# Token-major projection of V for the first two dilation groups, written straight to the attention value buffer, with the transpose path kept only for the third group

A Trainium2 kernel in raw Bass, reviewed for correctness before it was run.

## The reference

~~~python
import jax, jax.numpy as jnp
from jax import lax
import numpy as np
D_MODEL = 1024
BATCH = 1
SEQ = 1024
DEPTH = 1
HG_HEADS = 8
HG_KEY = 128
HG_VAL = D_MODEL // HG_HEADS
HG_FDIM = HG_HEADS * HG_KEY
HG_VDIM = HG_HEADS * HG_VAL
HG_CHUNK = 64
ATT_GROUPS = ((128, 1), (512, 4), (2048, 16))
N_GROUPS = 3
ATT_HEADS = 8
ATT_HEAD_DIM = 64
ATT_DIM = ATT_HEADS * ATT_HEAD_DIM
ROPE_THETA = 10000.0
N_BRANCH = 2
NORM_EPS = 1e-6
IN_SIZES = (HG_FDIM, HG_FDIM, HG_VDIM, HG_VDIM, 3 * N_GROUPS * ATT_DIM, ATT_DIM, N_BRANCH * D_MODEL)
IN_COLS = HG_FDIM * 2 + HG_VDIM * 2 + 3 * N_GROUPS * ATT_DIM + ATT_DIM + N_BRANCH * D_MODEL
IN_SPLITS = (HG_FDIM, 2 * HG_FDIM, 2 * HG_FDIM + HG_VDIM, 2 * HG_FDIM + 2 * HG_VDIM,
             2 * HG_FDIM + 2 * HG_VDIM + 3 * N_GROUPS * ATT_DIM,
             2 * HG_FDIM + 2 * HG_VDIM + 3 * N_GROUPS * ATT_DIM + ATT_DIM)
kernel_name = "hybrid_hgrn2_dilated_attn_gated_merge"
def rmsnorm(x, w):
    xf = x.astype(jnp.float32)
    y = xf * lax.rsqrt(jnp.mean(xf * xf, axis=-1, keepdims=True) + NORM_EPS)
    return (y * w.astype(jnp.float32)).astype(x.dtype)
def rope_tables(positions, dim):
    inv_freq = ROPE_THETA ** (-jnp.arange(0, dim, 2, dtype=jnp.float32) / dim)
    ang = positions.astype(jnp.float32)[..., None] * inv_freq
    return jnp.cos(ang), jnp.sin(ang)
def apply_rope(t, cos, sin):
    c = cos[:, :, None, None, :]
    s = sin[:, :, None, None, :]
    t1, t2 = jnp.split(t, 2, axis=-1)
    return jnp.concatenate([t1 * c - t2 * s, t2 * c + t1 * s], axis=-1)
def hgrn2_chunked(q, k, logf, v):
    B, S, H, K = q.shape
    V = v.shape[-1]
    C = HG_CHUNK
    nC = S // C
    def chunks(t):
        return t.reshape(B, nC, C, H, t.shape[-1]).transpose(1, 0, 3, 2, 4)
    causal = jnp.tril(jnp.ones((C, C), dtype=bool))
    def step(state, xs):
        qc, kc, gc, vc = xs
        b = jnp.cumsum(gc, axis=2)
        diff = b[:, :, :, None, :] - b[:, :, None, :, :]
        decay = jnp.exp(jnp.where(causal[:, :, None], diff, -jnp.inf))
        scores = jnp.einsum('bhtk,bhtsk,bhsk->bhts', qc, decay, kc)
        o = (jnp.einsum('bhts,bhsv->bhtv', scores, vc)
             + jnp.einsum('bhtk,bhkv->bhtv', qc * jnp.exp(b), state))
        b_last = b[:, :, -1:, :]
        state = (jnp.exp(b_last)[:, :, 0, :, None] * state
                 + jnp.einsum('bhsk,bhsv->bhkv', kc * jnp.exp(b_last - b), vc))
        return state, o
    s0 = jnp.zeros((B, H, K, V), jnp.float32)
    _, o = lax.scan(step, s0, (chunks(q), chunks(k), chunks(logf), chunks(v)))
    return o.transpose(1, 0, 3, 2, 4).reshape(B, S, H, V)
def dilated_window_attention(q, k, v, window, dilation):
    B, S, H, E = q.shape
    n = window // dilation
    M = S // dilation
    nblk = -(-M // n)
    Mp = nblk * n
    def to_residue(t):
        t = t.reshape(B, M, dilation, H, E).transpose(0, 2, 3, 1, 4)
        return jnp.pad(t, ((0, 0), (0, 0), (0, 0), (0, Mp - M), (0, 0)))
    def key_blocks(t):
        t = jnp.pad(t, ((0, 0), (0, 0), (0, 0), (n, 0), (0, 0))).reshape(B, dilation, H, nblk + 1, n, E)
        return jnp.concatenate([t[:, :, :, :-1], t[:, :, :, 1:]], axis=-2)
    qb = to_residue(q).reshape(B, dilation, H, nblk, n, E)
    kb = key_blocks(to_residue(k))
    vb = key_blocks(to_residue(v))
    s = jnp.einsum('brhcqe,brhcke->brhcqk', qb, kb) * (E ** -0.5)
    i = jnp.arange(n)[:, None]
    j = jnp.arange(2 * n)[None, :]
    dist = i + n - j
    c = jnp.arange(nblk)[:, None, None]
    valid = (dist >= 0) & (dist <= n) & (c * n - n + j >= 0)
    s = jnp.where(valid, s, -jnp.inf)
    m = jnp.max(s, axis=-1)
    p = jnp.exp(s - m[..., None])
    l = jnp.sum(p, axis=-1)
    o = jnp.einsum('brhcqk,brhcke->brhcqe', p, vb)
    def back(t):
        rest = t.shape[5:]
        t = t.reshape(B, dilation, H, Mp, *rest)[:, :, :, :M]
        t = jnp.moveaxis(t, 3, 1)
        return t.reshape(B, S, H, *rest)
    return back(o), back(m), back(l)
def hybrid_layer(x, cos, sin, norm_w, w_in, lb, hgrn_norm_w, w_branch_a, w_branch_b, w_out):
    B, S, _ = x.shape
    h = rmsnorm(x, norm_w)
    z = h @ w_in
    hq, hf, hi, hg, aqkv, ag, gates = jnp.split(z, IN_SPLITS, axis=-1)
    f = lb + (1.0 - lb) * jax.nn.sigmoid(hf.astype(jnp.float32))
    shp = (B, S, HG_HEADS, HG_KEY)
    q_a = jax.nn.silu(hq.astype(jnp.float32)).reshape(shp)
    o_a = hgrn2_chunked(q_a, (1.0 - f).reshape(shp), jnp.log(f).reshape(shp),
                        hi.astype(jnp.float32).reshape(B, S, HG_HEADS, HG_VAL))
    o_a = rmsnorm(o_a, hgrn_norm_w) * jax.nn.silu(hg.astype(jnp.float32)).reshape(B, S, HG_HEADS, HG_VAL)
    y_a = o_a.reshape(B, S, HG_VDIM).astype(x.dtype) @ w_branch_a
    aqkv = aqkv.astype(jnp.float32).reshape(B, S, 3, N_GROUPS, ATT_HEADS, ATT_HEAD_DIM)
    q_b = apply_rope(aqkv[:, :, 0], cos, sin)
    k_b = apply_rope(aqkv[:, :, 1], cos, sin)
    v_b = aqkv[:, :, 2]
    outs, maxes, dens = [], [], []
    for g, (window, dilation) in enumerate(ATT_GROUPS):
        o_g, m_g, l_g = dilated_window_attention(q_b[:, :, g], k_b[:, :, g], v_b[:, :, g], window, dilation)
        outs.append(o_g)
        maxes.append(m_g)
        dens.append(l_g)
    ms = jnp.stack(maxes)
    wts = jnp.exp(ms - jnp.max(ms, axis=0))
    den = jnp.sum(wts * jnp.stack(dens), axis=0)
    num = jnp.sum(wts[..., None] * jnp.stack(outs), axis=0)
    o_b = (num / den[..., None]).reshape(B, S, ATT_DIM) * jax.nn.silu(ag.astype(jnp.float32))
    y_b = o_b.astype(x.dtype) @ w_branch_b
    g_a, g_b = jnp.split(jax.nn.sigmoid(gates), N_BRANCH, axis=-1)
    merged = g_a * y_a + g_b * y_b
    return x + merged @ w_out
def setup_inputs(seed: int = 0) -> dict:
    key = jax.random.key(seed)
    ks = jax.random.split(key, 12)
    x = jax.random.normal(ks[0], (BATCH, SEQ, D_MODEL), jnp.float32)
    offsets = jax.random.randint(ks[1], (BATCH, 1), 0, 4096, dtype=jnp.int32)
    positions = offsets + jnp.arange(SEQ, dtype=jnp.int32)[None, :]
    norm_w = 1.0 + 0.02 * jax.random.normal(ks[2], (DEPTH, D_MODEL), jnp.float32)
    w_in = jax.random.normal(ks[3], (DEPTH, D_MODEL, IN_COLS), jnp.float32) * D_MODEL ** -0.5
    lb_logits = 0.5 * jax.random.normal(ks[4], (DEPTH + 1, HG_FDIM), jnp.float32)
    hgrn_norm_w = 1.0 + 0.02 * jax.random.normal(ks[5], (DEPTH, HG_VAL), jnp.float32)
    w_branch_a = jax.random.normal(ks[6], (DEPTH, HG_VDIM, D_MODEL), jnp.float32) * HG_VDIM ** -0.5
    w_branch_b = jax.random.normal(ks[7], (DEPTH, ATT_DIM, D_MODEL), jnp.float32) * ATT_DIM ** -0.5
    w_out = jax.random.normal(ks[8], (DEPTH, D_MODEL, D_MODEL), jnp.float32) * D_MODEL ** -0.5
    final_norm_w = 1.0 + 0.02 * jax.random.normal(ks[9], (D_MODEL,), jnp.float32)
    return {"x": x, "positions": positions, "norm_w": norm_w, "w_in": w_in, "lb_logits": lb_logits,
            "hgrn_norm_w": hgrn_norm_w, "w_branch_a": w_branch_a, "w_branch_b": w_branch_b,
            "w_out": w_out, "final_norm_w": final_norm_w}
def reference(x, positions, norm_w, w_in, lb_logits, hgrn_norm_w, w_branch_a, w_branch_b, w_out, final_norm_w):
    cos, sin = rope_tables(positions, ATT_HEAD_DIM)
    lower_bounds = jnp.cumsum(jax.nn.softmax(lb_logits.astype(jnp.float32), axis=0), axis=0)
    for layer in range(DEPTH):
        x = hybrid_layer(x, cos, sin, norm_w[layer], w_in[layer], lower_bounds[layer], hgrn_norm_w[layer],
                         w_branch_a[layer], w_branch_b[layer], w_out[layer])
    return rmsnorm(x, final_norm_w)
_drawn_inputs = setup_inputs
def setup_inputs(seed=0):
    import zlib
    import numpy as np
    out = dict(_drawn_inputs(seed))
    spreads = {}
    factors = {'norm_w': 5.93, 'lb_logits': 3.166, 'hgrn_norm_w': 23.616, 'final_norm_w': 8.113}
    for name, (base, spread) in spreads.items():
        noise = np.random.default_rng([zlib.crc32(name.encode()), seed]).standard_normal(out[name].shape)
        drawn = base * np.exp(spread * noise) if base else spread * noise
        out[name] = __import__('jax').numpy.asarray(drawn.astype(out[name].dtype))
    for name, factor in factors.items():
        out[name] = (out[name] * factor).astype(out[name].dtype)
    return out
~~~

## The kernel before

This version passed the check below.

Parts that the change does not touch are left out, as marked.

~~~python
import numpy as np
from contextlib import ExitStack
import concourse.bass as bass
from concourse import mybir
P = 128
D_MODEL = 1024
SEQ = 1024
KT = D_MODEL // P
HEADS = 8
NB = SEQ // P
HALF = SEQ // 2
GROUPS = 3
DILATIONS = (1, 4, 16)
PAIRS = 4
EDIM = 64
HG_CHUNKS = 6
AT_CHUNKS = 10
N_HG = HG_CHUNKS
HG_PAIRS = 3
N_PAIR = HG_PAIRS * (HEADS - 1)
N_SKIP = 2 * N_PAIR
N_AT = PAIRS * AT_CHUNKS
N_IN = N_HG + N_AT
SPANS = (2, 4, 8, 16, 32, 64)
EPS = 1e-6
NEG = -1e30
ROPE_THETA = 10000.0
TINY = 2.0 ** -64
# ... lines 29 to 45 left out
def shape_constants():
# ... lines 47 to 49 left out
    level[1] = np.tile(s == 2 * c, (1, 2))
    for j, span in enumerate(SPANS[:4]):
        t = (c // span) * 2 * span + span + c % span
        level[j + 2] = np.tile((t // (2 * span) == s // (2 * span)) & (s % (2 * span) < span), (1, 2))
# ... lines 54 to 60 left out
    col = np.stack([np.tile(inv, 4), sign, np.full(P, EPS), np.full(P, 1.0 / P)], 1).astype(np.float32)
# ... lines 62 to 68 left out
def build(nc, d, out):
    f32, f32r, bf16 = mybir.dt.float32, mybir.dt.float32r, mybir.dt.bfloat16
    u8, i32 = mybir.dt.uint8, mybir.dt.int32
    ACT = mybir.ActivationFunctionType
    ALU = mybir.AluOpType
    ctx = ExitStack()
    with ctx:
        sem = lambda name: ctx.enter_context(nc.semaphore(name))
# ... lines 77 to 210 left out
        z_ps = [ctx.enter_context(nc.psum_tensor(f"z_ps{s}", [P, HALF], f32)) for s in range(2)]
        pa, pb, pc = (ctx.enter_context(nc.psum_tensor(n, [P, 2, HALF], f32)) for n in ("pa", "pb", "pc"))
        h_d = nc.dram_tensor("h_d", [2, P, KT // 2, HALF], f32).ap()
        gate_d = nc.dram_tensor("gate_d", [2, HEADS, P, SEQ], f32).ap()
        o_a_d = nc.dram_tensor("o_a_d", [HEADS, P, SEQ], f32).ap()
        o_b_d = nc.dram_tensor("o_b_d", [PAIRS, P, SEQ], f32).ap()
        ag_d = nc.dram_tensor("ag_d", [PAIRS, P, SEQ], f32).ap()
        m_d = nc.dram_tensor("m_d", [PAIRS, 2 * GROUPS * NB, P], f32).ap()
# ... lines 219 to 270 left out
        ACT_SQUARES, DVE_SQUARES = (0, 2, 6, 7), (1, 3, 4, 5)
# ... lines 272 to 274 left out
        UNITS = [(g, h, m) for g in range(GROUPS) for h in range(2) for m in range(4 if g < 2 else 2)]
        N_UNITS = len(UNITS)
        UNIT_SLOTS = {1: (0,), 2: (1, 2, 3), 3: (4, 5), 4: (6, 7), 5: (8, 9), 6: (10, 11), 7: (12, 13), 8: (14, 15),
                      9: (16, 17), 10: (18, 19)}
        SUM_AFTER = [1, 3, 5, 7, 9, 11, 13, 15, 16, 17, 18, 19]
        SUM_SLOTS = {3: (0,), 4: (1,), 5: (2,), 6: (3,), 7: (4,), 8: (5,), 9: (6,), 10: (7, 8), 11: (9, 10), 12: (11,)}
        N_SUMS = len(SUM_AFTER)
        ROPE_STEPS = 16
        MASKS = 10
        PADS = 17
        N_BR = HEADS + PAIRS
        N_UNIT_HG = 3 + len(SPANS)
        UNIT_OF_LEVEL = (None, 0, 1, 2, 4, 6, 7, 8)
        UNIT_OF_DIAGONAL = (3, 5)
        DIAGONAL_AT = ((7, False), (8, False))
        N_FACTOR = 1 + len(SPANS)
        SPAN_AT = (0, 0, 512, 768, 896, 960, 992, 1008)
        MAX_SLOTS = {8 + u: ((u // 4, u % 4),) for u in range(8)} | {16: ((2, 0), (2, 1))}
        N_MAX = 2 * GROUPS * NB
# ... lines 294 to 314 left out
        PART_BUFFER = (0, 1, 2, 3, 4, 1, 2)
        PART_OF = (raw[:, 0], raw[:, 1], mix[:, 2], mix[:, 0], mix[:, 1], raw[:, 3], mix[:, 3])
        BANK_OF = ((0, 1, 2), (1, 2, 0), (2, 0, 1))
        ROLE = (0, 1, 0, 2, 0, 2, 0)
        early_half, late_half = slice(0, HALF), slice(HALF, SEQ)
        N_PART = 7
# ... lines 321 to 337 left out
        LEVEL_AT = ((5, False), (6, False), (8, True), (9, True), (10, True), (11, False))
# ... lines 339 to 342 left out
        HS_STEPS = 6 * (KT // 2)
# ... lines 344 to 350 left out
        def _(sp):
# ... lines 352 to 369 left out
            for c in range(HG_CHUNKS):
                sp.wait_ge(w_lo_done, c + 1)
                if c < 4:
                    sp.dma_start(w_stage[c % 2][:], d["w_in"][c + 2]).then_inc(w_loaded[c % 2], 16)
# ... lines 374 to 379 left out
            for s in range(2):
                sp.wait_ge(z_taken[s], 5)
            sp.dma_start(gate_d[0, 0], gate[0][:]).then_inc(gate_stored[0], 16)
            def load_raw(m, s):
# ... lines 384 to 443 left out
            def attention(i, prev, cur):
                for c in range(AT_CHUNKS):
                    n = N_HG + i * AT_CHUNKS + c
                    if cur:
                        if first(i) and c == 0:
                            sp.wait_ge(part_lo_done, N_PART * N_PAIR + 2)
                        else:
                            split = value(sp, w_seq(n))
                            sp.wait_ge(const_in, 32)
                            sp.wait_ge(w_lo_done, split)
                        load_stage(n + 2, c % 2)
                    if first(i) and c == 1:
# ... lines 456 to 458 left out
                    if prev and c == 0:
                        taken = value(sp, n)
                        sp.wait_ge(const_in, 32)
                        for s in range(2):
                            sp.wait_ge(z_taken[s], taken)
                        sp.dma_start(ag_d[bass.ds(i - 1, 1)].rearrange("a p t -> (a p) t"), s_ag[:]).then_inc(ag_stored, 16)
                    if cur and c == 9:
                        if isinstance(i, int) and i == PAIRS - 1:
                            sp.wait_ge(rope_sum, 6 * PAIRS)
                            for t in range(2):
                                sp.dma_start(br_in[t][:], o_a_d[t]).then_inc(br_loaded[t], 16)
# ... lines 470 to 486 left out
                    if cur and 1 <= c <= 6:
                        taken, rotated = value(sp, n), value(sp, i * 6 + c - 1)
                        sp.wait_ge(const_in, 32)
                        for s in range(2):
                            sp.wait_ge(z_taken[s], taken)
                        if c > 1:
                            sp.wait_ge(rope_sum, rotated)
                        elif prev:
                            kept = value(sp, 16 * i)
# ... lines 496 to 503 left out
                    if prev and cur and c == 7:
                        rotated = value(sp, i * 6 + 6)
                        sp.wait_ge(const_in, 32)
                        sp.wait_ge(rope_sum, rotated)
                        sp.dma_start(s_ag[:], ag_d[bass.ds(i - 1, 1)].rearrange("a p t -> (a p) t")).then_inc(ag_loaded, 16)
                    if prev and cur and c == 8:
                        done = value(sp, 2 * i)
                        sp.wait_ge(const_in, 32)
                        sp.wait_ge(ob_done, done)
                        sp.dma_start(o_b_d[bass.ds(i - 1, 1)].rearrange("a p t -> (a p) t"), o_b[:]).then_inc(ob_stored, 16)
            attention(0, False, True)
            with sp.Fori(1, PAIRS - 1) as i:
                attention(i, True, True)
            attention(PAIRS - 1, True, True)
            for t in range(2, N_BR - 1):
                if t >= 4:
                    sp.wait_ge(br_lo_done, t - 3)
                if t == 2:
                    sp.wait_ge(avt_made, 3 * PAIRS)
                if t == 3:
                    sp.wait_ge(m_stored, 16 * PAIRS)
                src = o_a_d[t] if t < HEADS else o_b_d[t - HEADS]
                sp.dma_start(br_in[t % 4][:], src).then_inc(br_loaded[t % 4], 16)
            for j in range(KT):
                n = N_IN + 2 * j
                for c in range(2):
                    sp.wait_ge(w_lo_done, w_seq(n + c))
                    load_stage(n + c + 2, c)
                    if j == c == 0:
                        sp.wait_ge(br_lo_done, N_BR - 1)
                    if j and c == 0:
                        for s in range(2):
                            sp.wait_ge(z_taken[s], n - 1)
                    elif j:
                        sp.wait_ge(mg_sum, 2 * j)
                    sp.dma_start(g_in[c][:], gate_d[c, j]).then_inc(g_loaded[c], 16)
            def load_out(c):
# ... lines 541 to 543 left out
            for c in (6, 7):
                sp.wait_ge(w_lo_done, w_seq(N_IN + 16 + c - 6))
                load_out(c)
            for s in range(2):
                sp.wait_ge(z_made[s], N_IN + 16)
            load_y(0)
            for c in range(2, 6):
# ... lines 551 to 566 left out
        def _(pool):
# ... lines 568 to 606 left out
            for i in range(PAIRS):
                pool.wait_ge(mx_made, i * 20 + 20)
                nc.gpsimd.memset(q_sh[2][0][EDIM:, :], 0.0).then_inc(q2_cleared, 1)
                pool.wait_ge(q2_cleared, 2 * i + 1)
                nc.gpsimd.memset(q_sh[2][1][0:EDIM, :], 0.0).then_inc(q2_cleared, 1)
        @block.tensor
        def _(pe):
# ... lines 614 to 637 left out
            for hf in range(2):
                t = slice(HALF * hf, HALF * (hf + 1))
                for n in range(2):
                    dst = (z_ps[hf][:], pc[:, hf, :])[n]
                    pe.wait_ge(w_lo_done, n + 1)
                    for k in range(KT):
                        if n == 0:
# ... lines 645 to 650 left out
                        elif (n, hf) == (1, 0) and 3 <= k < 7:
                            if k == 3:
                                pe.wait_ge(xn_done, 8)
                            x_transpose(KT + k - 3)
                    last.then_inc(z_made[hf], 1)
            def project(n, s, hf, ks=range(KT)):
                t = slice(HALF * hf, HALF * (hf + 1))
                for k in ks:
                    if k == 0:
# ... lines 660 to 662 left out
                        elif hf == 0:
                            pe.wait_ge(w_lo_done, w_seq(n))
                        if after_pairs:
                            pe.wait_ge(sum_taken, 3 * N_PAIR - 2 + 2 * hf)
                            if hf:
                                pe.wait_ge(h_back, 32)
                        else:
                            pe.wait_ge(z_taken[hf], 1 if isinstance(n, int) and n == 2 else n)
                    nc.tensor.matmul(z_ps[hf][:], w_hi[s][:, k, :], h_hi[:, k, t], start=k == 0, stop=False)
                    nc.tensor.matmul(z_ps[hf][:], w_hi[s][:, k, :], h_lo[:, k, t], start=False, stop=False)
                    last = nc.tensor.matmul(z_ps[hf][:], w_lo[s][:, k, :], h_hi[:, k, t], start=False, stop=k == KT - 1)
                if k == KT - 1:
                    last.then_inc(z_made[hf], 1)
            PRODUCT_OF = ((h_hi[:, 0:KT // 2, early_half], h_lo[:, 0:KT // 2, early_half]),
                          (h_hi[:, KT // 2:, early_half], h_lo[:, KT // 2:, early_half]),
# ... lines 678 to 709 left out
            def level_product(i, j):
# ... lines 711 to 716 left out
                if j == 1:
                    if first(i):
                        for s in range(2):
                            pe.wait_ge(z_taken[s], 2)
                    else:
                        pe.wait_ge(q_in, i)
# ... lines 723 to 744 left out
            def v_transposes(i):
                if first(i):
                    for s in range(2):
                        pe.wait_ge(z_taken[s], 3)
                else:
                    pe.wait_ge(sum_taken, 3 * pair(i, 1) + 1)
# ... lines 751 to 837 left out
            def maxima_of_both(i, m):
                pe.wait_ge(q2_rounded, i * 2 + 2)
                pe.wait_ge(rope_sum, i * 6 + 6)
                if max_bank(i, 2, m) is pc and not first(i):
                    pe.wait_ge(ob_taken, i * N_SUMS)
                else:
                    pe.wait_ge(mx_taken, i * N_MAX + max_count(14 + 2 * m if first(i) else 16))
                for blk, at, _ in max_queries(2, m):
                    cols = slice(P * blk, P * blk + P)
                    for h in range(2):
                        rows = slice(EDIM * h, EDIM * (h + 1))
                        last = nc.tensor.matmul(max_bank(i, 2, m)[:, h, at:at + P], q_hi2[h][rows, cols], k_hi2[rows, cols], start=True, stop=True)
                        if blk == 4 * m + 3:
                            last.then_inc(mx_made, 1)
            def scores_t(i, u):
                g, h, m = UNITS[u]
                base = (i - 1) * N_UNITS
                if u == 0:
                    pe.wait_ge(shift_done, 3 * i)
                    pe.wait_ge(av_taken, i * 6)
                if u in (0, 8, 16):
                    pe.wait_ge(rows_in[g], i * 32)
                if u >= 2:
                    pe.wait_ge(pt_done, base + u - 1)
                pe.wait_ge(qk_lo_done, i * 4)
                pe.wait_ge(q_dupped, i * 4)
                pe.wait_ge(k_copied, i * 4)
                pe.wait_ge(padded, PADS)
                pe.wait_ge(rope_sum, i * 6)
                units = unit_keys(g, m)
                cols = sum(P * n for _, _, n in units)
                bank = pb[:, u % 2, 0:cols]
                twice = lambda ap, n: ap.rearrange("p (a c) -> p a c", a=1).to_broadcast([P, n, ap.shape[1]])
                mask = twice(mask_b[:, 3 * P:4 * P], 4) if g == 2 else mask_b[:, 0:cols] if cols == 3 * P else twice(mask_b[:, 0:2 * P], 2)
                nc.tensor.matmul(bank, ident_b[:], mask, start=True, stop=False)
                for blk, at, n in units:
                    dst = pb[:, u % 2, at:at + P * n]
                    ks, qs = slice(P * blk, P * blk + P), slice(P * blk, P * (blk + n))
                    if g < 2:
                        nc.tensor.matmul(dst, k_two[g][h][:, ks], q_two[g][h][:, qs], start=False, stop=False)
                    last = nc.tensor.matmul(dst, k_sh[g][h][:, ks], q_sh[g][h][:, qs], start=False, stop=blk == units[-1][0])
                last.then_inc(st_made, 1)
            def weighted(i, u):
                g, h, m = UNITS[u]
                pe.wait_ge(pt_done, (i - 1) * N_UNITS + u + 1)
                made = (i - 1) * N_SUMS
                for blk, at, n in unit_keys(g, m):
                    for q in range(n):
                        bank = (blk + q) // 4
                        opens = (blk + q) % 4 == 0 and q == (1 if g == 0 and blk else 0)
                        closes = (blk + q) % 4 == 3 and q == 0
                        if opens:
                            k = (2 * g + h) * 2 + bank
                            if k >= 2:
                                pe.wait_ge(ob_taken, made + k - 1)
                        last = nc.tensor.matmul(pc[:, bank, P * ((blk + q) % 4):P * ((blk + q) % 4 + 1)], vb[:, g, blk, EDIM * h:EDIM * h + P],
                                                pt[u % 2][:, at + P * q:at + P * q + P], start=opens, stop=closes)
                last.then_inc(pu_made, 1)
            def attention(i, prev, cur):
                for slot in range(2 * AT_CHUNKS):
                    c = slot // 2
                    if first(i):
                        for part_of in range(2):
                            project(N_HG + c, c % 2, slot % 2, range(4 * part_of, 4 * part_of + 4))
                            hgrn_tail(HEADS, slot, part_of == 0)
                    elif cur:
                        project(N_HG + i * AT_CHUNKS + c, c % 2, slot % 2)
                    if first(i):
                        if slot == 8:
                            pe.wait_ge(ms_ln, 2 * HEADS)
                        if slot == 9:
                            pe.wait_ge(on_done, HEADS)
                    if prev:
                        for u in UNIT_SLOTS.get(slot, ()):
                            scores_t(i, u)
                            if u:
                                weighted(i, u - 1)
                        if slot == 11:
                            weighted(i, N_UNITS - 1)
                    if not cur:
                        for hf in range(2):
                            if 3 <= slot < 7:
                                branch(0, 0, hf, (slot - 3,))
                            elif slot == 12:
                                branch(0, 0, hf, (4, 5, 6, 7))
                            elif slot == 13:
                                branch(0, 1, hf, (0, 1, 2))
                    if cur:
                        for g, m in MAX_SLOTS.get(slot, ()):
                            if g == 2:
                                maxima_of_both(i, m)
                            else:
                                for h in range(2):
                                    maxima(i, g, m, h)
                    if cur and slot == 17:
                        maxed, summed = value(pe, i * N_MAX + N_MAX), value(pe, i * N_SUMS)
                        pe.wait_ge(const_in, 32)
                        pe.wait_ge(mx_taken, maxed)
                        if prev:
                            pe.wait_ge(ob_taken, summed)
                        nc.tensor.transpose(pc[0:2 * GROUPS * NB, 0, 0:P], m_all[:], ident[:]).then_inc(mt_made, 1)
                    if cur and slot in (14, 16, 18):
                        g = (slot - 14) // 2
                        for s in range(2):
                            pe.wait_ge(z_taken[s], N_HG + i * AT_CHUNKS + 7 + g)
                        if g:
                            pe.wait_ge(av_taken, i * 6 + 2 * g)
                        for b in range(NB):
                            last = nc.tensor.transpose(pb[:, b // 4, P * (b % 4):P * (b % 4 + 1)], v_t[:, P * b:P * b + P], ident[:])
                        last.then_inc(avt_made, 1)
            def branch(j, b, hf, ks=None):
                n = N_IN + 2 * j + b
                src_hi, src_lo = ((oa_hi, oa_lo), (ob_hi, ob_lo))[b]
                kt = (HEADS, PAIRS)[b]
                t = slice(HALF * hf, HALF * (hf + 1))
                dst = z_ps[hf][:] if b == 0 else pa[:, hf, :]
                for k in ks or range(kt):
                    if j == 0:
                        pe.wait_ge(br_lo_done, HEADS * b + k + 1)
                    if k == 0:
                        pe.wait_ge(w_lo_done, w_seq(n))
                        pe.wait_ge(z_taken[hf], n - b if j == 0 else n - 1)
                    wk = branch_tiles(n).start + k
                    nc.tensor.matmul(dst, w_hi[b][:, wk, :], src_hi[:, k, t], start=k == 0, stop=False)
                    nc.tensor.matmul(dst, w_hi[b][:, wk, :], src_lo[:, k, t], start=False, stop=False)
                    last = nc.tensor.matmul(dst, w_lo[b][:, wk, :], src_hi[:, k, t], start=False, stop=k == kt - 1)
                if k == kt - 1 and (j, b) != (1, 0):
                    last.then_inc(z_made[hf], 2 if (j, b) == (0, 1) else 1)
            pe.wait_ge(mask_done, MASKS)
            attention(0, False, True)
# ... lines 968 to 987 left out
            quarter = slice(0, 2 * P)
            pe.wait_ge(w_lo_done, w_seq(N_IN + 17))
            pe.wait_ge(mg_lo_done, 2 * KT - 2)
            qa_bank = (z_ps[0][:, quarter], z_ps[1][:, quarter], pb[:, 0, quarter], pb[:, 1, quarter])
            for t in range(4):
                if t < 2:
                    pe.wait_ge(z_taken[t], N_IN + 16)
                out_product(qa_bank[t], t, wq_hi, wq_lo, quarter, range(KT - 1))
            pe.wait_ge(mg_lo_done, 2 * KT - 1)
            for t in range(NB):
# ... lines 998 to 1001 left out
                out_product(qa_bank[t % 4], t, wq_hi, wq_lo, quarter, range(KT - 1 if t < 4 else 0, KT)).then_inc(qa_made, 1)
            pe.wait_ge(w_lo_done, w_seq(N_IN + 21))
            pe.wait_ge(ob_taken, N_SUMS * PAIRS)
            for t in range(NB):
# ... lines 1006 to 1011 left out
                if t == 0:
                    pe.wait_ge(w_lo_done, w_seq(N_IN + 23))
                out_product(dst[:, 1, 0:2 * P], t, oa_hi, oa_lo, slice(6 * P, 8 * P)).then_inc(pb_made, 1)
        @block.scalar
        def _(act):
# ... lines 1017 to 1035 left out
            def split_hi(n, s):
# ... lines 1037 to 1039 left out
                else:
                    if not isinstance(n, int) or n >= 2:
                        act.wait_ge(z_made[1], n - 1)
                    act.wait_ge(w_loaded[s], w_count(n, s))
                nc.scalar.activation(w_hi[s][:], staged(n, s), ACT.Copy).then_inc(w_hi_done, 1)
            def w_count(n, s):
                return 16 * (n // 2 + (n < N_HG)) if isinstance(n, int) else (n - s) * 8
            def take(n, hf, dst, func, **kw):
                act.wait_ge(z_made[hf], n + 1)
                src = pc[:, hf, :] if isinstance(n, int) and n == 1 else z_ps[hf][:]
                nc.scalar.activation(dst[:, HALF * hf:HALF * (hf + 1)], src, func, **kw).then_inc(z_taken[hf], 1)
            def take_v(n, hf):
                act.wait_ge(z_made[hf], n + 1)
                t = slice(HALF * hf, HALF * (hf + 1))
                nc.scalar.activation(first_of_pairs(vt[:, t]), first_of_pairs(z_ps[hf][:]), ACT.Copy)
                nc.scalar.activation(second_of_pairs(vt[:, t])[:, :, ::-1], second_of_pairs(z_ps[hf][:]), ACT.Copy).then_inc(z_taken[hf], 1)
            square(0)
            root(0, 2)
# ... lines 1058 to 1066 left out
            act.wait_ge(rs_done, 3)
            nc.scalar.activation(x_in[:, 7, :], x_in[:, 7, :], ACT.Copy, scale=x_rs[:, 7:8]).then_inc(xn_done, 1)
            for u in range(KT, 2 * KT):
                take_x(u)
            def k_take(i):
                act.wait_ge(kt_made, i + 1)
                if not first(i):
                    act.wait_ge(sq_lo_done, i)
                nc.scalar.activation(k_tok[:], pc[:].rearrange("p b (c k) -> p (b c) k", k=P), ACT.Copy).then_inc(kt_taken, 1)
            def v_take(i):
                act.wait_ge(vt_made, i + 1)
                if not first(i):
                    act.wait_ge(on_done, i)
                nc.scalar.activation(vv[:], pc[:].rearrange("p b (c k) -> p (b c) k", k=P), ACT.Copy).then_inc(v_taken, 1)
            def early_keys(i, j):
                span = SPANS[j - 2] if j >= 2 else 1
# ... lines 1083 to 1095 left out
            def split_part_hi(m, u):
# ... lines 1097 to 1101 left out
                if first_pair and u in (0, 1):
                    act.wait_ge(z_made[1], N_HG - 1)
                elif first_pair and u in (2, 3):
                    act.wait_ge(z_made[1], N_HG)
                elif not first_pair or u in (5, 6):
                    act.wait_ge(product_made, N_PART * m + (-6, -1, 0, -3, -2, 2, 3)[u])
                nc.scalar.activation(part_hi(PART_BUFFER[u]), PART_OF[u].rearrange("p (k c) -> p k c", c=P), ACT.Copy).then_inc(part_hi_done, 1)
            def copy_bank(i, p, u):
                m = pair(i, p)
# ... lines 1111 to 1151 left out
            def round_sums(n, half):
                act.wait_ge(hs_step, HS_STEPS)
                ks = slice(2 * half, 2 * half + 2)
                if n < 3:
                    nc.scalar.activation(hs_hi[n][:, ks, :], hs_sum[n][:, ks, :], ACT.Copy).then_inc(hs_hi_done, 1)
                else:
                    act.wait_ge(h_saved, 32)
                    act.wait_ge(z_made[1], N_HG)
                    nc.scalar.activation(h_hi[:, ks, late_half], hs3[:, ks, :], ACT.Copy).then_inc(hs_hi_done, 1)
            def round_diagonal(i):
                act.wait_ge(diag_made, i + 1)
                if not first(i):
                    act.wait_ge(ms_made, i * 2)
                nc.scalar.activation(sq_hi[:], o_sq[:], ACT.Copy).then_inc(diag_hi_done, 1)
            def hgrn_cur(i, slot):
                if slot == 3:
# ... lines 1168 to 1268 left out
            def attention(i, prev, cur):
                for slot in range(2 * AT_CHUNKS):
# ... lines 1271 to 1286 left out
                                act.wait_ge(gate_stored[s], 16 * HEADS)
                        if slot == 12:
                            act.wait_ge(padded, 1)
                    if prev and hf == 0:
                        unit_exps(i, slot)
                    if cur and 4 <= slot <= 10 and hf == 0:
                        j = (slot - 4) // 2
                        act.wait_ge(rope_sum, i * 6 + j + 1)
                        if prev:
                            act.wait_ge(st_made, (i - 1) * N_UNITS + (8, 16)[j // 2])
                        for h in range(2):
                            rows = slice(EDIM * h, EDIM * (h + 1))
                            nc.scalar.activation((q_two, k_two)[j % 2][j // 2][h][rows, :], zz[j % 2][rows, :], ACT.Copy).then_inc(qk_hi_done, 1)
                    if cur and slot == 14:
                        act.wait_ge(rope_sum, i * 6 + 5)
                        for h in range(2):
                            rows = slice(EDIM * h, EDIM * (h + 1))
                            nc.scalar.activation(q_hi2[h][rows, :], q_sh[2][h][rows, :], ACT.Copy).then_inc(q2_rounded, 1)
                    if cur and slot in (15, 17, 19):
                        g = (slot - 15) // 2
                        act.wait_ge(avt_made, i * 3 + g + 1)
                        for b in range(2):
                            dst = vb[:, g, 4 * b:4 * b + 4, :].rearrange("p c (x e) -> p c x e", e=EDIM)[:, :, 0:3:2, :]
                            nc.scalar.activation(dst, pb[:, b, :].rearrange("p (c x e) -> p c x e", c=4, x=2), ACT.Copy).then_inc(av_taken, 1)
                    if cur:
                        if c < 6:
                            if c >= 2:
                                act.wait_ge(qk_lo_done, i * 4 + c - 1)
                            if prev and slot == 0:
                                act.wait_ge(avt_made, i * 3)
                            if prev and slot == 2:
                                act.wait_ge(m_stored, 16 * i)
                            r = DILATIONS[c // 2]
                            w = HALF // r
                            dst = zz[c % 2][:].rearrange("p (r i) -> p r i", r=r)[:, :, w * hf:w * (hf + 1)]
                            act.wait_ge(z_made[hf], n + 1)
                            nc.scalar.activation(dst, z_ps[hf][:].rearrange("p (i r) -> p r i", r=r), ACT.Copy,
                                                 scale=0.125 if c % 2 == 0 else 1.0).then_inc(z_taken[hf], 1)
                            if slot in (4, 8):
                                j = (slot - 4) // 2
                                act.wait_ge(qk_hi_done, i * 8 + 2 * j + 2)
                                for h in range(2):
                                    own, other = slice(EDIM * h, EDIM * (h + 1)), slice(EDIM * (1 - h), EDIM * (2 - h))
                                    nc.scalar.activation(q_two[j // 2][h][other, :], q_two[j // 2][h][own, :].bitcast(f32), ACT.Copy).then_inc(q_dupped, 1)
                            if slot in (6, 10):
                                j = (slot - 4) // 2
                                act.wait_ge(qk_hi_done, i * 8 + 2 * j + 2)
                                for h in range(2):
                                    rows = slice(EDIM * h, EDIM * (h + 1))
                                    nc.scalar.activation(k_sh[j // 2][h][rows, :], k_two[j // 2][h][rows, :].bitcast(f32), ACT.Copy).then_inc(k_copied, 1)
                        elif c < 9:
                            g = c - 6
                            act.wait_ge(z_made[hf], n + 1)
                            if g == 0 and hf == 0:
                                act.wait_ge(rope_sum, i * 6 + 5)
                            elif hf == 0:
                                act.wait_ge(avt_made, i * 3 + g)
                            r = DILATIONS[g]
                            w = HALF // r
                            dst = v_t[:].rearrange("p (r i) -> p r i", r=r)[:, :, w * hf:w * (hf + 1)]
                            nc.scalar.activation(dst, z_ps[hf][:].rearrange("p (i r) -> p r i", r=r), ACT.Copy).then_inc(z_taken[hf], 1)
                        else:
                            if hf == 0:
                                act.wait_ge(rope_sum, i * 6 + 6)
                                if prev:
                                    act.wait_ge(den_ag, i)
                            take(n, hf, s_ag, ACT.Silu)
                    if first(i) and slot == 6:
                        norm_ln(HEADS, 0)
                        norm_ln(HEADS, 1)
                    if first(i) and slot == 7:
                        norm_exp(HEADS)
                    if first(i) and slot == 3:
                        act.wait_ge(rope_step, ROPE_STEPS)
                        nc.scalar.activation(cos_t[:], cos_t[:], ACT.Sin).then_inc(sin_done, 1)
                        nc.scalar.activation(sin_t[:], sin_t[:], ACT.Sin).then_inc(sin_done, 1)
                    if prev and slot == (14 if cur else 13):
                        act.wait_ge(ob_taken, i * N_SUMS)
                        nc.scalar.activation(r_den[0:EDIM, :], acc[0][EDIM:P, :], ACT.Ln).then_inc(den_ln, 1)
                        nc.scalar.activation(r_den[EDIM:P, :], acc[1][0:EDIM, :], ACT.Ln).then_inc(den_ln, 1)
                        act.wait_ge(den_ln, 2 * i)
                        nc.scalar.activation(r_den[:], r_den[:], ACT.Exp, scale=-1.0).then_inc(den_done, 1)
# ... lines 1369 to 1375 left out
                    if cur and slot == 17:
                        act.wait_ge(mt_made, i + 1)
                        if prev:
                            act.wait_ge(m_stored, 16 * i)
                        nc.scalar.activation(m_t, pc[0:2 * GROUPS * NB, 0, 0:P], ACT.Copy, scale=-1.0).then_inc(mt_taken, 1)
            def branch_hi(t):
                if t == 0:
                    act.wait_ge(z_made[1], N_IN)
                if t == HEADS:
                    act.wait_ge(st_made, (PAIRS - 1) * N_UNITS + 16)
# ... lines 1386 to 1391 left out
                dst = oa_hi[:, t, :] if t < HEADS else ob_hi[:, t - HEADS, :]
                nc.scalar.activation(dst, src[:], ACT.Copy).then_inc(br_hi_done, 1)
            def branch_w_hi(n):
                kt = HEADS if n % 2 == 0 else PAIRS
                act.wait_ge(z_made[1], n - 1 if n % 2 == 0 or n < N_IN + 2 else n - 3)
                act.wait_ge(w_loaded[n % 2], w_count(n, n % 2))
                nc.scalar.activation(w_hi[n % 2][:, branch_tiles(n), :], w_stage[n % 2][:, 0:kt, :], ACT.Copy).then_inc(w_hi_done, 1)
            attention(0, False, True)
            with act.Fori(1, PAIRS - 1) as i:
# ... lines 1401 to 1405 left out
            def split_out_hi(n):
# ... lines 1407 to 1411 left out
                if c == 2:
                    act.wait_ge(z_made[1], N_IN + 16)
                dst = wq_hi if c < 2 else oa_hi
                nc.scalar.activation(dst[:, :, P * c:P * c + P], out_stage(c), ACT.Copy).then_inc(w_hi_done, 1)
            for j in range(KT):
                for b in range(2):
# ... lines 1418 to 1426 left out
                for hf in range(2):
                    t = slice(HALF * hf, HALF * (hf + 1))
                    act.wait_ge(mg_sum, 2 * j + hf + 1)
                    nc.scalar.activation(mg_hi[:, j, t], part[:, t], ACT.Copy).then_inc(mg_hi_done, 1)
            for c in range(2, 8):
                split_out_hi(N_IN + 16 + c)
# ... lines 1433 to 1446 left out
            act.wait_ge(ors2_done, NB)
            nc.scalar.activation(yy[:, t, 0:HALF], yy[:, t, 0:HALF], ACT.Copy, scale=o_stat[:, 2, t:t + 1]).then_inc(out_act, 1)
        @block.vector
        def _(dve):
# ... lines 1451 to 1469 left out
            def split_lo(n, s):
                dve.wait_ge(w_hi_done, w_seq(n))
                nc.vector.tensor_tensor(w_lo[s][:], staged(n, s), w_hi[s][:].bitcast(f32), ALU.subtract).then_inc(w_lo_done, 1)
            def square(t):
                dve.wait_ge(x_loaded[t], 16)
# ... lines 1475 to 1485 left out
            def early_sum(k):
                dve.wait_ge(h_lo_done, k + 1)
                nc.vector.tensor_tensor(hs_sum[1 + k // 4][:, k % 4, :], h_hi[:, k, early_half].bitcast(f32), h_lo[:, k, early_half].bitcast(f32), ALU.add).then_inc(early_done, 1)
            square(1)
            scale_rows(1, 0, 2, (0, 1))
            square(3)
            scale_rows(2, 2, 4, (2, 3))
            for hf in range(2):
# ... lines 1494 to 1496 left out
                for u in range(KT * hf, KT * hf + KT):
                    k, ts = u % KT, slice(HALF * hf, HALF * (hf + 1))
                    dve.wait_ge(h_hi_done, u + 1)
                    nc.vector.scalar_tensor_tensor(h_lo[:, k, ts], (pa, pb)[u // 2 % 2][:, u % 2, :], norm_w[:, k:k + 1],
                                                   h_hi[:, k, ts].bitcast(f32), ALU.mult, ALU.subtract).then_inc(h_lo_done, 1)
                    if u in (2, 5):
                        square(4 + u // 5)
# ... lines 1504 to 1507 left out
            def keys(i):
                if first(i) or (isinstance(i, int) and i == 1):
                    for s in range(2):
                        dve.wait_ge(z_taken[s], HG_CHUNKS if i else 1)
                else:
                    dve.wait_ge(f_in, i - 1)
# ... lines 1514 to 2022 left out
def kernel(**inputs):
# ... lines 2024 to 2041 left out
    d = {k: nc.dram_tensor(k, v.shape, mybir.dt.from_np(v.dtype), kind="ExternalInput").ap() for k, v in arrays.items()}
    out = nc.dram_tensor("out", (SEQ, D_MODEL), mybir.dt.float32, kind="ExternalOutput").ap()
# ... lines 2044 to 2047 left out
~~~

## The change

For dilations 1 and 4, the V chunks are now projected with the tokens of `h` as the stationary operand and the weights as the moving one. The result in `z_ps` is then already token-major in residue order. ScalarE copies it directly into `vb`, so the trip through `v_t`, the TensorE transposes into `pb` and the second copy disappear for those groups. The dilation-16 group keeps the old path, and `avt_made` and `av_taken` are recounted to one and two per pair.

~~~diff
--- before.py
+++ after.py
@@ -518,9 +518,9 @@
             for t in range(2, N_BR - 1):
                 if t >= 4:
                     sp.wait_ge(br_lo_done, t - 3)
                 if t == 2:
-                    sp.wait_ge(avt_made, 3 * PAIRS)
+                    sp.wait_ge(avt_made, PAIRS)
                 if t == 3:
                     sp.wait_ge(m_stored, 16 * PAIRS)
                 src = o_a_d[t] if t < HEADS else o_b_d[t - HEADS]
                 sp.dma_start(br_in[t % 4][:], src).then_inc(br_loaded[t % 4], 16)
@@ -853,9 +853,11 @@
                 g, h, m = UNITS[u]
                 base = (i - 1) * N_UNITS
                 if u == 0:
                     pe.wait_ge(shift_done, 3 * i)
-                    pe.wait_ge(av_taken, i * 6)
+                    pe.wait_ge(av_taken, i * 2)
+                    for s in range(2):
+                        pe.wait_ge(z_taken[s], N_HG + i * AT_CHUNKS)
                 if u in (0, 8, 16):
                     pe.wait_ge(rows_in[g], i * 32)
                 if u >= 2:
                     pe.wait_ge(pt_done, base + u - 1)
@@ -892,15 +894,36 @@
                                 pe.wait_ge(ob_taken, made + k - 1)
                         last = nc.tensor.matmul(pc[:, bank, P * ((blk + q) % 4):P * ((blk + q) % 4 + 1)], vb[:, g, blk, EDIM * h:EDIM * h + P],
                                                 pt[u % 2][:, at + P * q:at + P * q + P], start=opens, stop=closes)
                 last.then_inc(pu_made, 1)
+            def project_v(n, s, hf, g):
+                r = DILATIONS[g]
+                for blk in range(4 * hf, 4 * hf + 4):
+                    per = NB // r
+                    tokens = lambda t, k: t[:, k, :].rearrange("p (i r) -> p r i", r=r)[:, blk // per, P * (blk % per):P * (blk % per + 1)]
+                    dst = z_ps[hf][:, P * (blk % 4):P * (blk % 4 + 1)]
+                    for k in range(KT):
+                        if k == 0 and blk % 4 == 0:
+                            if hf == 0:
+                                pe.wait_ge(w_lo_done, w_seq(n))
+                            pe.wait_ge(z_taken[hf], n)
+                        nc.tensor.matmul(dst, tokens(h_hi, k), w_hi[s][:, k, :], start=k == 0, stop=False)
+                        nc.tensor.matmul(dst, tokens(h_hi, k), w_lo[s][:, k, :], start=False, stop=False)
+                        last = nc.tensor.matmul(dst, tokens(h_lo, k), w_hi[s][:, k, :], start=False, stop=k == KT - 1)
+                last.then_inc(z_made[hf], 1)
             def attention(i, prev, cur):
                 for slot in range(2 * AT_CHUNKS):
                     c = slot // 2
                     if first(i):
                         for part_of in range(2):
-                            project(N_HG + c, c % 2, slot % 2, range(4 * part_of, 4 * part_of + 4))
+                            if c in (6, 7):
+                                if part_of == 0:
+                                    project_v(N_HG + c, c % 2, slot % 2, c - 6)
+                            else:
+                                project(N_HG + c, c % 2, slot % 2, range(4 * part_of, 4 * part_of + 4))
                             hgrn_tail(HEADS, slot, part_of == 0)
+                    elif cur and c in (6, 7):
+                        project_v(N_HG + i * AT_CHUNKS + c, c % 2, slot % 2, c - 6)
                     elif cur:
                         project(N_HG + i * AT_CHUNKS + c, c % 2, slot % 2)
                     if first(i):
                         if slot == 8:
@@ -935,14 +958,11 @@
                         pe.wait_ge(mx_taken, maxed)
                         if prev:
                             pe.wait_ge(ob_taken, summed)
                         nc.tensor.transpose(pc[0:2 * GROUPS * NB, 0, 0:P], m_all[:], ident[:]).then_inc(mt_made, 1)
-                    if cur and slot in (14, 16, 18):
-                        g = (slot - 14) // 2
+                    if cur and slot == 18:
                         for s in range(2):
-                            pe.wait_ge(z_taken[s], N_HG + i * AT_CHUNKS + 7 + g)
-                        if g:
-                            pe.wait_ge(av_taken, i * 6 + 2 * g)
+                            pe.wait_ge(z_taken[s], N_HG + i * AT_CHUNKS + 9)
                         for b in range(NB):
                             last = nc.tensor.transpose(pb[:, b // 4, P * (b % 4):P * (b % 4 + 1)], v_t[:, P * b:P * b + P], ident[:])
                         last.then_inc(avt_made, 1)
             def branch(j, b, hf, ks=None):
@@ -1301,20 +1321,19 @@
                         act.wait_ge(rope_sum, i * 6 + 5)
                         for h in range(2):
                             rows = slice(EDIM * h, EDIM * (h + 1))
                             nc.scalar.activation(q_hi2[h][rows, :], q_sh[2][h][rows, :], ACT.Copy).then_inc(q2_rounded, 1)
-                    if cur and slot in (15, 17, 19):
-                        g = (slot - 15) // 2
-                        act.wait_ge(avt_made, i * 3 + g + 1)
+                    if cur and slot == 19:
+                        act.wait_ge(avt_made, i + 1)
                         for b in range(2):
-                            dst = vb[:, g, 4 * b:4 * b + 4, :].rearrange("p c (x e) -> p c x e", e=EDIM)[:, :, 0:3:2, :]
+                            dst = vb[:, 2, 4 * b:4 * b + 4, :].rearrange("p c (x e) -> p c x e", e=EDIM)[:, :, 0:3:2, :]
                             nc.scalar.activation(dst, pb[:, b, :].rearrange("p (c x e) -> p c x e", c=4, x=2), ACT.Copy).then_inc(av_taken, 1)
                     if cur:
                         if c < 6:
                             if c >= 2:
                                 act.wait_ge(qk_lo_done, i * 4 + c - 1)
                             if prev and slot == 0:
-                                act.wait_ge(avt_made, i * 3)
+                                act.wait_ge(avt_made, i)
                             if prev and slot == 2:
                                 act.wait_ge(m_stored, 16 * i)
                             r = DILATIONS[c // 2]
                             w = HALF // r
@@ -1336,16 +1355,17 @@
                                     nc.scalar.activation(k_sh[j // 2][h][rows, :], k_two[j // 2][h][rows, :].bitcast(f32), ACT.Copy).then_inc(k_copied, 1)
                         elif c < 9:
                             g = c - 6
                             act.wait_ge(z_made[hf], n + 1)
-                            if g == 0 and hf == 0:
-                                act.wait_ge(rope_sum, i * 6 + 5)
-                            elif hf == 0:
-                                act.wait_ge(avt_made, i * 3 + g)
-                            r = DILATIONS[g]
-                            w = HALF // r
-                            dst = v_t[:].rearrange("p (r i) -> p r i", r=r)[:, :, w * hf:w * (hf + 1)]
-                            nc.scalar.activation(dst, z_ps[hf][:].rearrange("p (i r) -> p r i", r=r), ACT.Copy).then_inc(z_taken[hf], 1)
+                            if g < 2:
+                                dst = vb[:, g, 4 * hf:4 * hf + 4, :].rearrange("p c (x e) -> p c x e", e=EDIM)[:, :, 0:3:2, :]
+                                src = z_ps[hf][:].rearrange("p (c x e) -> p c x e", c=4, x=2)
+                            else:
+                                if hf == 0:
+                                    act.wait_ge(rope_sum, i * 6 + 5)
+                                dst = v_t[:].rearrange("p (r i) -> p r i", r=DILATIONS[g])[:, :, HALF // DILATIONS[g] * hf:HALF // DILATIONS[g] * (hf + 1)]
+                                src = z_ps[hf][:].rearrange("p (i r) -> p r i", r=DILATIONS[g])
+                            nc.scalar.activation(dst, src, ACT.Copy).then_inc(z_taken[hf], 1)
                         else:
                             if hf == 0:
                                 act.wait_ge(rope_sum, i * 6 + 6)
                                 if prev:
~~~

## The check

The check is the build for the chip, then a run in the instruction-level simulator with its race detector on. The run must end, and the outputs must be finite and agree with the reference within bounds. The ways it can end:

A. it passes
B. a data race: two accesses to the same memory (SBUF, PSUM or DRAM) that nothing orders, a PSUM bank conflict among them
C. a semaphore race: a wait that different increments can meet, or an increment or clear that is not ordered with a wait and can change what the wait sees
D. deadlock or hang: instructions wait on each other for ever, whether the build finds the cycle, the simulator stops, or the run times out
E. NaN or inf turns up in an output or on the way
F. wrong values: finite, but they differ from the reference by more than the check allows
G. a read of memory that was never written or still holds another tile's data, or an access out of bounds
H. the build refuses the kernel: no space, an operand or instruction that the hardware rules do not allow, or a check of the builder such as low-precision accumulation
I. the chip stops the program with an error

## The review, before the run

**Layout.**
- For r=1, `per`=8 and block `blk` is tokens 128·blk onward. For r=4, `per`=2, so `blk // per` is the residue and `blk % per` the half of its 256 positions. This matches the old `(r i)` order of `v_t`.
- Output columns are the chunk's 128 features, two heads of 64. `"p (c x e)"` into `[:, :, 0:3:2, :]` is the same [P,4,2,64] copy that read `pb` before.
- The products hi·hi, hi·lo and lo·hi are unchanged in kind.

**`z_ps` accumulation.** Four groups share one bank, each opening with `start=k == 0`. Each group finishes its 24 matmuls before the next opens. The Trainium skill's PSUM page says a starting matmul clears the written bits of the bank but not the data, so finished blocks survive. `maxima_of_both` already packs blocks this way.

**`z_ps` ordering.** Block 0 or 4 waits `pe.wait_ge(z_taken[hf], n)`. One `z_made[hf]` increment follows the last block, as in `project`. `w_hi` and `w_lo` reuse still hangs on `z_made[1]`, raised after all reads.

**`h` contents.** The r=4 blocks read both token halves even for hf=0. The late half was overwritten by `round_sums`. `project(N_HG, …, hf=1)` waits `h_back` 32 long before chunk 6 on the same queue. Safe.

**`vb`, write after read.** The old pair's last reader is `weighted(i, N_UNITS - 1)` in slot 11. `project_v` of chunk 6 follows in slot 12 on PE, and ScalarE writes only after `z_made[hf]` reaches n+1. Safe for groups 0 and 1. Group 2 is written after `avt_made` i+1.

**`vb`, read after write.** `scores_t` with u=0 waits `av_taken` i·2 (two increments per pair) and `z_taken[s]` N_HG+10i, which covers chunks 6 and 7 of pair i-1. With `cur`, the slot 0 and 1 projections have already demanded that count. For i=PAIRS it is N_IN=46, reached by the last `take` without help from later PE work. No cycle.

**`pb`.** The slot-18 transposes follow every `weighted`, which waited `pt_done` for all 20 units. In the first pass they run later than the old slot-14 ones. The next `scores_t` waits for both ScalarE reads.

**`v_t`.**
- Its use pattern implies that it shares memory with `zz[0]` and with `br_in[2]`.
- The chunk-8 write keeps `rope_sum` i·6+5.
- The transposes wait `z_taken` N_HG+10i+9, which is chunk 8 taken.
- The next slot-0 write waits `avt_made` i, and the tail load waits PAIRS. All agree with one increment per pair.

**Deadlock.** PE slot 18 needs ScalarE's slot-17 take. That take needs only PE's slot-17 projection, and the `mt_made` wait comes after it. ScalarE slot 19 needs the slot-18 transposes, already issued. The removed waits only loosen the order. In the first pass `project_v` runs whole before `hgrn_tail`. PE has already waited `on_done` HEADS in slot 9, so nothing should need the old split.

**Operands.** If `vb` and `pt` are f32r, f32r matmuls with 128 moving columns already exist in `weighted`. For r=4 the stationary operand has a free step of four elements. This is a plain access pattern, though no shown matmul has a strided stationary side.

**Least trust.** The first pass now writes `vb` in slot 12 instead of slot 15. If `vb` shares memory with recurrence buffers, or is cleared whole by GpSimd, an order is needed there. ScalarE's `if slot == 12: act.wait_ge(padded, 1)` comes before the write. The `z_made` chain also carries PE's `on_done` wait. Both point to safety, but the allocation and the GpSimd pads are not shown. A stale `av_taken` or `avt_made` count in unseen lines would hang; every visible one is updated.

Chances: A 79%, B 7%, C 1%, D 4%, E 1%, F 3%, G 1%, H 4%, I 0%.

Forecast: A

## The result

The version passed the check. It also gave the right result on a Trainium2 chip.

## Which parts matter

Each of these was run through the same check:

- the change without its part at lines 857 to 857 (from `pe.wait_ge(av_taken, i * 6)`) of the kernel before: deadlocked ("DeadlockException: Deadlock detected! / simulate(): machine quiescent with 13 timeline(s) still parked — deadlock: /   core 0 I-1035: parked on SemWait { wait: SyncWait { sync_type: semaphore, id: 201, ant_name: Some("mx_made"), wait_mode: sem_ge_imm, wait_value: Some(40), wait_reg: None }, receive_overhead_ns: 35 }")
- the change without its part at lines 896 to 903 (from `def attention(i, prev, cur):`) of the kernel before: gave wrong values ("output 0 (1, 1024, 1024): relative error 3.120e-01 (under 2e-2 is asked for); farthest at (0, 453, 684): -0.7115446925163269 for -16.487281799316406")
- the change without its part at lines 1316 to 1347 (from `act.wait_ge(avt_made, i * 3)`) of the kernel before: deadlocked ("DeadlockException: Deadlock detected! / simulate(): machine quiescent with 51 timeline(s) still parked — deadlock: /   core 0 I-1031: parked on SemWait { wait: SyncWait { sync_type: semaphore, id: 201, ant_name: Some("mx_made"), wait_mode: sem_ge_imm, wait_value: Some(20), wait_reg: None }, receive_overhead_ns: 35 }")

## Why

**The two engines now agree on what `z_ps` holds.** `project_v` uses 128 tokens of `h` as the stationary operand and `w_hi` or `w_lo` as the moving one, so partitions of `z_ps` are tokens and columns are features. ScalarE then copies with `src = z_ps[hf][:].rearrange("p (c x e) -> p c x e", c=4, x=2)` into `vb`. The run that kept the old PE projection beside the new copy decides this. Nothing hung, since both forms raise `z_made[hf]` once per half, but the result was off by a relative 3.120e-01.

**Block order.** For r=1, `per` is 8 and the block is tokens 128·blk onward. For r=4, `per` is 2, so `blk // per` is the residue and `blk % per` its half, the order the old `v_t` view gave. For r=16, `NB // r` is 0 and `blk // per` would divide by zero. A block there spans two residues of 64, so that group keeps the transposes (not run otherwise).

**Four sums in one bank.** `z_ps[hf]` is 512 fp32 wide, one 2 KiB bank. The Trainium skill's PSUM page says that an opening matmul clears written bits over the bank but not data. Each block's `for k in range(KT)` finishes before the next block opens. With k outside and blk inside, later openings would clear bits of unfinished sums (not run).

**`av_taken`.** It now rises by two per pair, in ScalarE slot 19, and `scores_t` waits `i * 2`. With `i * 6` kept, PE stops in slot 1 of the i=1 trip, asking for 6 when 2 have come. The next two need PE's transposes in slot 18 of that trip, later in PE's own code. That trip's maxima are also later, so `mx_made` stays at 20. The reported waiter wants 40, which matches Pool's `pool.wait_ge(mx_made, i * 20 + 20)` at i=1.

**`avt_made`.** It now rises once per pair. In the run with ScalarE's old take restored, slot 14 of the first pass, chunk n=13, waits `avt_made` for 1 before its copy. PE raises it only in slot 18. PE reaches slot 16 first, where `project` of n=14 waits `z_taken[0]` for 14, the count that very copy would give. `maxima_of_both` comes after that projection, so `mx_made` is short of the 20 in the message. The sync engine's `sp.wait_ge(avt_made, PAIRS)` asks for 4, exactly what four pairs give. Left at 12 it could never be met (not run alone).

**Reuse of `vb`.** PE's last reader of the old pair is `weighted(i, N_UNITS - 1)` in slot 11. `project_v` starts in slot 12, and ScalarE writes only after `act.wait_ge(z_made[hf], n + 1)`. Reads of group 0's part of `vb` placed after slot 12's projection could lose that order (not run).

**First read of the new `vb`.** `scores_t` waits `z_taken[s]` for `N_HG + i * AT_CHUNKS`, past chunks 6 and 7. In the trips that project (`cur`), the slot 0 and 1 projections wait for the same count, and ScalarE makes those copies before its slot-19 ones. The evidence does not show whether the added `z_taken` waits are needed, since no run dropped them with `i * 2` in place.

**`v_t`.** The moved `rope_sum` wait of `i * 6 + 5` is already met on ScalarE in slot 14 of the same trip, so it is a safeguard.

The allocations of `vb` and `v_t`, and the pads, lie in left-out lines. For them the evidence is the pass and the right result on the chip.

## On a chip

A simulator pass alone would leave open whether the hardware takes a stationary operand with a free step of four elements, and whether four sums opened in turn in one bank survive. The stated right result on a Trainium2 chip settles both for this kernel; the second also follows from the Trainium skill's PSUM page. Nothing shown says whether the change is faster.

## The review in hindsight

The forecast was right. Its deciding steps were the counts ("All agree with one increment per pair", "two increments per pair") and the order of slot 11, slot 12 and `z_made` for `vb`. Two left-out-part runs show that stale counts do hang, as its remark on unseen lines expected.

One step was weaker than it sounded: "f32r matmuls with 128 moving columns already exist in `weighted`". The dtypes of `vb` and `pt` are not in the printed code, so that was no proof of legality; the pass supplied it. It credited the `rope_sum` wait at chunk 8 without noticing that the same wait stands earlier in ScalarE's slot 14.

Least trust went to possible sharing of memory by `vb` and to stale counts in unseen lines. The runs show breakage in the pairing of PE layout with ScalarE copy and in the two recounted semaphores, all of which the review had traced.

## What to carry to other kernels

When a change removes some of a semaphore's increments, list every wait on it on every engine and recompute the count per trip: one stale multiplier was enough to deadlock here. When a producer's output layout changes, change its consumer in the same step. If the handshake counts are unchanged, a mismatch need not hang and may show up as wrong values, as it did here. When several sums, each opening with `start=True`, share a PSUM bank and quadrant, finish each before the next opens.
